# A change to a kernel

A Trainium2 kernel in raw Bass. Each change is traced through the code before it is run; then its result is given, and at the end why.

## The inputs

From the reference program:

~~~python
D_MODEL = 1024
BATCH = 1
SEQ = 256
DEPTH = 4
DEC_BATCH = 8
DEC_SEQ = 1
PAST_LEN = 1024
PAGE_SIZE = 128
N_MIXERS = 3
N_A = (DEPTH + 2) // 3
N_B = (DEPTH + 1) // 3
N_C = DEPTH // 3
EPS = 1e-6
F32 = jnp.float32
M_DINNER = 2 * D_MODEL
M_HEADDIM = 64
M_HEADS = M_DINNER // M_HEADDIM
M_GROUPS = 4
M_DSTATE = 128
M_CONV = 4
M_GN = M_GROUPS * M_DSTATE
M_CONV_DIM = M_DINNER + 2 * M_GN
M_PROJ = M_DINNER + M_CONV_DIM + M_HEADS
M_CHUNK = 128
N_HEADS = 16
HEAD_DIM = D_MODEL // N_HEADS
KV_HEADS = 4
HPG = N_HEADS // KV_HEADS
KV_DIM = KV_HEADS * HEAD_DIM
CMP_BLOCK = 32
CMP_STRIDE = 16
SEL_BLOCK = 64
SEL_TOPK = 16
WINDOW = 512
SEL_QBLK = 32
WIN_QBLK = 128
NSA_PROJ = N_HEADS * HEAD_DIM + 6 * KV_DIM + 3 * N_HEADS
SCALE = HEAD_DIM ** -0.5
REL_BUCKETS = 32
REL_MAX_DIST = 128
H_DK = 128
H_HEADS = D_MODEL // H_DK
H_DV = D_MODEL // H_HEADS
H_CHUNK = 32
MOE_GROUPS = 4
MOE_EPG = 4
MOE_EXPERTS = MOE_GROUPS * MOE_EPG
MOE_TOPK = 2
MOE_FF = 512
~~~

The reference program's inputs, by name, type and shape:

~~~text
x_prompt: float32 [1, 256, 1024]
x_sample: float32 [8, 1, 1024]
state_ssm: float32 [2, 8, 32, 64, 128]
state_conv: float32 [2, 8, 3, 3072]
cache_kv_cmp: float32 [1, 80, 128, 2, 4, 64]
cache_kv_sel: float32 [1, 80, 128, 2, 4, 64]
cache_kv_win: float32 [1, 8, 512, 2, 4, 64]
state_hgrn: float32 [1, 8, 8, 128, 128]
page_table: int32 [8, 8]
norm_g: float32 [4, 2, 1024]
rel_table: float32 [32, 16]
m_w_in: float32 [2, 1024, 5152]
m_conv_w: float32 [2, 4, 3072]
m_conv_b: float32 [2, 3072]
m_dt_bias: float32 [2, 32]
m_a_log: float32 [2, 32]
m_d: float32 [2, 32]
m_norm_g: float32 [2, 2048]
m_w_out: float32 [2, 2048, 1024]
n_w_in: float32 [1, 1024, 2608]
n_q_g: float32 [1, 64]
n_k_g: float32 [1, 3, 64]
n_cmp_pe: float32 [1, 2, 32, 64]
n_cmp_w1: float32 [1, 2, 2048, 64]
n_cmp_w2: float32 [1, 2, 64, 64]
n_w_out: float32 [1, 1024, 1024]
h_w_in: float32 [1, 1024, 4096]
h_lb: float32 [4, 1024]
h_norm_g: float32 [1, 128]
h_w_out: float32 [1, 1024, 1024]
moe_w_rg: float32 [4, 1024, 4]
moe_b_rg: float32 [4, 4]
moe_w_re: float32 [4, 1024, 16]
moe_b_re: float32 [4, 16]
moe_w1: float32 [4, 16, 1024, 512]
moe_w3: float32 [4, 16, 1024, 512]
moe_w2: float32 [4, 16, 512, 1024]
~~~

## The kernel

This version passes the check below. Parts that the changes do not touch are left out, as marked.

~~~python
import math
from contextlib import ExitStack, contextmanager
import numpy as np
import concourse.bass as bass
from concourse import mybir
ALU = mybir.AluOpType
ACT = mybir.ActivationFunctionType
AX = mybir.AxisListType
F32 = mybir.dt.float32
I32 = mybir.dt.int32
U32 = mybir.dt.uint32
D = 1024
LP = 256
NB = 8
T = LP + NB
KT = D // 128
# ... lines 17 to 19 left out
CI = DI // 128
NCH = 24
# ... lines 22 to 35 left out
NE = 16
FF = 512
CAP = 64
UNTAKEN = 1000
# ... lines 40 to 53 left out
def constants():
# ... lines 55 to 80 left out
    c["slot_no"] = np.tile(np.arange(2 * CAP) - UNTAKEN * 1.0, (128, 1))
# ... lines 82 to 88 left out
    off, at = {}, 0
# ... lines 90 to 110 left out
class Count:
    def __init__(self, sem, step=1):
        self.sem, self.step, self.n, self.start = sem, step, 0, 0
        self.turn = 0
    def one(self):
        self.n += self.step
        return self.sem, self.step
    def of(self, i, per, k):
        return self.sem, i * (per * self.step) + (self.start + k * self.step)
    def now(self):
        return self.sem, self.turn + self.n
    def at(self, k):
        return self.sem, self.start + k * self.step
# ... lines 124 to 131 left out
class Core:
    def __init__(self, nc, ctx):
        self.nc, self.ctx, self.counts, self.blocks = nc, ctx, {}, 0
        self.owned, self.spare, self.made = {}, {}, 0
        self.bank = [ctx.enter_context(nc.psum_tensor(f"bank{i}", [128, 512], F32)) for i in range(8)]
    def sb(self, name, shape, dt=F32, ctx=None):
        return (ctx or self.ctx).enter_context(self.nc.sbuf_tensor(name, shape, dt))
    def count(self, name, step=1):
        if name not in self.counts:
            self.counts[name] = Count(self.ctx.enter_context(self.nc.semaphore(name)), step)
        return self.counts[name]
    @contextmanager
    def own(self):
        def count(name, step=1, soft=False):
            if name not in self.owned:
                spare = self.spare.setdefault((step, soft), [])
                if spare:
                    c = spare.pop()
                else:
                    c = Count(self.ctx.enter_context(self.nc.semaphore(f"own_{self.made}")), step)
                    self.made += 1
                c.start, c.soft = c.n, soft
                self.owned[name] = c
            return self.owned[name]
        yield count
# ... lines 157 to 162 stand in the diff
            c.start = c.n
        with self.nc.Block(no_gpsimd_drain=True) as b:
# ... lines 165 to 167 left out
        self.core = core
# ... lines 169 to 203 left out
def build(nc, I, O):
    with ExitStack() as ctx:
        core = Core(nc, ctx)
        sb, count, bank = core.sb, core.count, core.bank
# ... lines 208 to 210 left out
        xT = sb("xT", [128, KT, T])
# ... lines 212 to 217 left out
        def cst(name):
            a, n = coff[name]
            return consts[:, a:a + n]
# ... lines 221 to 223 left out
        ident, ones = cst("ident"), cst("ones")
# ... lines 225 to 263 left out
            def link(ins):
                ins.then_inc(*c.one())
                eng.wait_ge(*c.now())
                return ins
# ... lines 268 to 374 left out
def ssd_layer(env, count, j, layer):
    (nc, core, I, O, W, cst, par, xT, uT, eps, scratch, linker, ident, ones, w_dt) = (
        env[k] for k in ("nc", "core", "I", "O", "W", "cst", "par", "xT", "uT", "eps", "scratch", "linker", "ident", "ones", "w_dt"))
    bank = core.bank
# ... lines 379 to 386 left out
    conv_begun, dec_added, conv_silu = count("conv_begun"), count("dec_added"), count("conv_silu")
# ... lines 388 to 420 left out
    with ExitStack() as st:
        def sb(name, shape, dt=F32):
            return core.sb(n + name, shape, dt, st)
# ... lines 424 to 456 left out
        with core.block() as block:
# ... lines 458 to 856 left out
            def _(dve):
# ... lines 858 to 880 left out
                def step(i):
# ... lines 882 to 895 left out
                def weigh(u):
# ... lines 897 to 901 left out
                    for out, r in ((xdt, 0), (xdd, 32)):
                        ins = nc.vector.tensor_tensor(out[:, u % 2].rearrange("p (h d) -> p h d", h=8), src,
# ... lines 904 to 919 left out
                def take_rows(u):
                    g = u // 2
                    dve.wait_ge(*rows_made.at(u + 1))
                    for i in range(4):
                        k = 4 * g + i
                        ins = nc.vector.scalar_tensor_tensor(out=xbc[:, k, chunk(u)], in0=xbc[:, k, chunk(u)], scalar=par("m_d", j * CI + k),
# ... lines 926 to 1007 left out
                for t in range(KT):
# ... lines 1009 to 1011 left out
                    nc.vector.tensor_tensor(xT[:, t], xT[:, t], part[t % 2], ALU.add).then_inc(*out_added.one())
# ... lines 1013 to 1015 left out
def moe(env, layer):
    (nc, core, I, O, W, cst, par, xT, uT, eps, scratch, linker, ident, ones) = (
        env[k] for k in ("nc", "core", "I", "O", "W", "cst", "par", "xT", "uT", "eps", "scratch", "linker", "ident", "ones"))
    count, bank = core.count, core.bank
    pe_done, act_done, dve_done = (count(n) for n in ("pe_done", "act_done", "dve_done"))
    n = f"e{layer}_"
    TT = 3
    tok0 = (T - 128, 0, 128)
    PAIR = 2 * CAP
    PAIRS = NE // 2
    FOUR = 4
    with ExitStack() as st:
        def sb(name, shape, dt=F32):
            return core.sb(n + name, shape, dt, st)
# ... lines 1030 to 1033 left out
        ahead = sb("ahead", [128, TT * 5, 4, 4])
# ... lines 1035 to 1037 left out
        taken = sb("taken", [128, TT + 1, NE])
        row = sb("row", [128, TT * NE])
# ... lines 1040 to 1048 stand in the diff
        halves = tuple((t, h) for t in range(TT) for h in range(2))
        mark = {}
# ... lines 1051 to 1064 left out
        def in_room(at, shape):
            size = math.prod(shape[1:])
            names = "abcd"[:len(shape) - 1]
            flat = room[0:shape[0], at:at + size]
            return flat.rearrange(f"p ({' '.join(names)}) -> p {' '.join(names)}", **dict(zip(names, shape[1:])))
# ... lines 1070 to 1072 left out
        w_row = in_room(0, [128, TT, 2, CAP])
        from_row = in_room(384, [PAIR, T])
        pos, base = sb("pos", [128, 2, NE]), sb("base", [128, TT, NE])
        held = sb("held", [128, 2, NE])
        spot, jump, bound = (sb(name, [128, 2, PAIRS]) for name in ("spot", "jump", "bound"))
        slot, weight = sb("slot", [128, TT, PAIRS]), sb("weight", [128, TT, PAIRS])
        from_prompt, from_last = sb("from_prompt", [128, 2, CAP]), sb("from_last", [128, 2, CAP], I32)
        xg = in_room(648, [128, EK, PAIR])
        sg = in_room(1672, [PAIR, FF])
        hg = in_room(2184, [PAIR, FF])
# ... lines 1083 to 1088 stand in the diff
            _, full, _, parts, fills = place(number(p, key))
            return full.sem, 16 * parts * (fills + 1)
# ... lines 1091 to 1099 left out
        gate_filled, up_filled, turned, down_filled = count("gate_filled"), count("up_filled"), count("turned"), count("down_filled")
        gathered, back_filled, weights_turned = count("gathered"), count("back_filled"), count("weights_turned")
# ... lines 1102 to 1107 stand in the diff
        norms = [{name: count(f"{name}_{way}") for name in ("x_squared", "x_norm_step")} for way in ("gathered", "dense")]
# ... lines 1109 to 1117 stand in the diff
            for c, total in (("x_squared", KT), ("x_norm_step", 4)):
                gathered_total[norms[0][c]] = dense_total[norms[1][c]] = total
        if layer == 3:
            for way, totals in zip(y_sent, (gathered_total, dense_total)):
                totals[way] = 16 * KT
        def store_y(act, sent, ended):
            for c in range(KT):
                act.wait_ge(*ended(c))
                act.dma_start(O["yT"][:, c], xT[:, c]).then_inc(*sent.one())
        def square_x(act, norm, b, ended):
            for c in range(KT):
                act.wait_ge(*ended(c))
                if c == 0:
                    nc.scalar.activation(x_rs[:, 0:1], eps[:, 0:1], ACT.Sqrt)
                nc.scalar.activation(x_sq[:, c], xT[:, c], ACT.Square).then_inc(*norm["x_squared"].one())
            act.wait_ge(*norm["x_norm_step"].at(1))
            nc.scalar.activation(x_rs[:], bank[b][:, 0:env["QT4"]], ACT.Sqrt, bias=eps[:, 0:1], scale=1.0 / D).then_inc(*norm["x_norm_step"].one())
        def sum_x(pe, norm, b):
# ... lines 1136 to 1138 left out
            mm.then_inc(*norm["x_norm_step"].one())
            env["keep_warm"](ones, xT[:, 0], 2)
            pe.wait_ge(*norm["x_norm_step"].at(3))
            env["spread_quarters"](x_rs[:]).then_inc(*norm["x_norm_step"].one())
        def norm_x(dve, norm):
            dve.wait_ge(*norm["x_norm_step"].at(2))
            nc.vector.reciprocal(x_rs[:], x_rs[:]).then_inc(*norm["x_norm_step"].one())
        def only(norm, *names):
            return tuple(norm[name] for name in names) if layer < 3 else ()
        def stored(way):
            return (y_sent[way],) if layer == 3 else ()
        def leave(eng, totals, counts):
            for c in counts:
                eng.sem_inc(c.sem, totals[c])
        with core.block() as block:
# ... lines 1154 to 1164 left out
            def _(dve):
                link = linker(dve, dve_done)
                TTn = nc.vector.tensor_tensor
# ... lines 1168 to 1188 left out
                link(nc.vector.tensor_reduce(top[:], sets, AX.X, ALU.max))
                link(TTn(ex[:].rearrange("p t g e -> p (t g) e"), sets, top[:].rearrange("p (a o) -> p a o", o=1).to_broadcast([128, TT * 5, 4]), ALU.subtract))
# ... lines 1191 to 1193 left out
                                                    in1=bank[0][:, 0:TT * NE], op0=ALU.mult, op1=ALU.add))
                first, second = slice(0, PAIRS), slice(PAIRS, NE)
# ... lines 1196 to 1206 stand in the diff
                        nc.vector.tensor_tensor(mask[:], numbers, bound, ALU.is_ge).then_inc(*to_row_ready.one())
                def save_places():
# ... lines 1209 to 1212 left out
                def free_places(done):
# ... lines 1214 to 1221 left out
                    link(nc.vector.scalar_tensor_tensor(out=bound[:], in0=spot[:], scalar=-float(CAP), in1=bound[:], op0=ALU.add, op1=ALU.is_ge))
                    link(TTn(bound[:], bound[:], held[:, :, second], ALU.mult))
                    link(TTn(spot[:], spot[:], jump[:], ALU.add))
                    link(TTn(spot[:], spot[:], bound[:], ALU.add))
                    link(TTn(jump[:], taken[:, 1:TT, first], taken[:, 1:TT, second], ALU.add))
                    link(nc.vector.scalar_tensor_tensor(out=spot[:], in0=jump[:], scalar=2.0 * UNTAKEN, in1=spot[:], op0=ALU.mult, op1=ALU.add))
# ... lines 1228 to 1233 stand in the diff
                                            places.to_broadcast([128, NE, NB]), ALU.is_equal).then_inc(*first_rows.one())
                def add_decode(h, p):
                    few = xg[:, 4 * h:4 * h + 4].rearrange("p k (e r) -> p k e r", e=2)[:, :, :, 0:NB]
                    decode = x_dec[:, 4 * h:4 * h + 4].rearrange("p k (e q) r -> p k e (q r)", e=2)[:, :, :, bass.ds(p * NB, NB)]
                    nc.vector.tensor_tensor(few, few, decode, ALU.add).then_inc(*xg_ready.one())
                def fill_first(h):
                    nc.vector.tensor_copy(xg[:, 4 * h:4 * h + 4], bank[X[h]][:].rearrange("p (k r) -> p k r", k=4)).then_inc(*xg_copied.one())
                    dve.wait_ge(*xg_copied.now())
                    add_decode(h, 0)
                def fill(p):
                    def spread(mask):
                        return mask[:].rearrange("p (o e) r -> p o (e r)", o=1).to_broadcast([128, 4, PAIR])
                    dve.wait_ge(*to_row_ready.now())
                    for h in range(2):
                        dve.wait_ge(*gathered.of(p, 2, 3 + h))
                        nc.vector.tensor_tensor(xg[:, 4 * h:4 * h + 4], bank[Y[h]][:].rearrange("p (k r) -> p k r", k=4), spread(from_prompt), ALU.mult) \
                            .then_inc(*xg_copied.one())
                    for h in range(2):
                        dve.wait_ge(*xg_copied.now())
                        nc.vector.tensor_copy(v[:, 0, 7:8], v[:, 0, 5:6])
                        nc.vector.copy_predicated(xg[:, 4 * h:4 * h + 4], spread(from_last), bank[X[h]][:].rearrange("p (k r) -> p k r", k=4)) \
                            .then_inc(*xg_copied.one())
# ... lines 1256 to 1262 stand in the diff
                    link = linker(dve, done)
                    dve.wait_ge(*act_done.at(8))
                    chosen = taken[:, 0:TT].rearrange("p t (g e) -> p t g e", g=4)
                    link(TTn(rank[:, :, 1:5], ex[:, :, 1:5], chosen, ALU.mult))
                    link(nc.vector.tensor_reduce(one(3), rank[:, :, 1:5].rearrange("p t g e -> p t (g e)"), AX.X, ALU.add))
                    link(nc.vector.tensor_reduce(one(4), ex[:, :, 0], AX.X, ALU.add))
                    link(nc.vector.scalar_tensor_tensor(out=one(3), in0=one(3), scalar=1.0, in1=one(4), op0=ALU.max, op1=ALU.mult))
                    link(nc.vector.reciprocal(one(3), one(3)))
# ... lines 1271 to 1278 stand in the diff
                    dve.wait_ge(*gate_ready.of(p, 1, 1))
# ... lines 1280 to 1287 stand in the diff
                        dve.sem_inc(*x_added.one())
                    for h in range(2):
                        dve.wait_ge(*dec_gathered.at(1 + h))
                        nc.vector.tensor_copy(x_dec[:, 4 * h:4 * h + 4].rearrange("p k e r -> p k (e r)"),
                                              bank[DEC[h]][:].rearrange("p (k c) -> p k c", k=4)).then_inc(*dec_kept.one())
                        dve.wait_ge(*dec_kept.at(1 + h))
                        dve.wait_ge(*gathered.at(1 + h))
# ... lines 1295 to 1300 stand in the diff
                    pair(PAIRS - 1, True)
                    if layer < 3:
                        norm_x(dve, norms[0])
                    leave(dve, dense_total, (h_used, weighted, y_used, combT_ready, comb_made, *only(norms[1], "x_norm_step")))
                    return told
                def dense_program():
# ... lines 1307 to 1316 left out
                    with dve.Fori(0, PAIRS // FOUR) as turn, weighted.each(turn, 8 * FOUR, PAIRS // FOUR), h_used.each(turn, 8 * FOUR, PAIRS // FOUR), \
                            y_used.each(turn, 16 * FOUR, PAIRS // FOUR):
                        for p, j in ((p, j) for p in range(FOUR) for j in range(2)):
                            cb = combb[:, bass.ds(turn * FOUR + (p + PAIRS * j), 1)].rearrange("p e t -> p (e t)")
                            for f in range(4):
                                dve.wait_ge(*silu_done.of(turn, 8 * FOUR, 8 * p + 4 * j + f + 1))
# ... lines 1323 to 1325 left out
                            for c in range(8):
                                dve.wait_ge(*y_filled.of(turn, 16 * FOUR, 16 * p + 8 * j + c + 1))
                                if c == 7:
                                    for h in range(2):
                                        dve.sem_inc(*free_of(p, ("moe_w2", h, j)))
# ... lines 1331 to 1337 stand in the diff
                link(nc.vector.tensor_scalar(crowded[:], most[0:1], CROWDED_FROM + 0.5, None, ALU.is_gt))
# ... lines 1339 to 1352 left out
            def _(pe):
# ... lines 1354 to 1362 left out
                nc.tensor.matmul(bank[0][:, 0:(TT + 1) * NE], cst("earlier"), at, start=True, stop=False)
# ... lines 1364 to 1368 left out
                def gather_first(h):
# ... lines 1370 to 1382 stand in the diff
                        mm = nc.tensor.matmul(bank[DEC[h]][:, 128 * c:128 * c + 128], u_nat[:, 0, 4 * h + c], to_first[:].rearrange("p e r -> p (e r)"),
                                              start=True, stop=True)
                    mm.then_inc(*dec_gathered.one())
                def pair(p, last):
                    for h in range(2):
                        pe.wait_ge(*xg_ready.of(p, 2, h + 1))
                        for name, b in (("moe_w1", GATE), ("moe_w3", UP)):
# ... lines 1390 to 1396 stand in the diff
                                    mm = nc.tensor.matmul(bank[b][CAP * j:CAP * j + CAP, :], xg[:, EK // 2 * h + k, CAP * j:CAP * j + CAP],
                                                          rows_of(p, key)[:, k], start=(h + k == 0), stop=(h == 1 and k == EK // 2 - 1))
                                    if k == EK // 2 - 1 and not (h == 1 and j == 1):
# ... lines 1400 to 1420 stand in the diff
                            key = ("moe_w2", f // 2, j)
                            mm = nc.tensor.matmul(bank[Y[c]][CAP * j:CAP * j + CAP, :], hT[:, f, CAP * j:CAP * j + CAP],
# ... lines 1423 to 1428 left out
                    for f in range(2):
                        for c in range(2):
                            if f == 0 and not last:
                                pe.wait_ge(*xg_copied.of(p, 4, 3 + c))
# ... lines 1433 to 1435 left out
                    for c in range(2):
# ... lines 1437 to 1452 stand in the diff
                def gathered_program():
# ... lines 1454 to 1456 left out
                    for p in range(PAIRS - 1):
                        pair(p, False)
                    ahead = pair(PAIRS - 1, True)
# ... lines 1460 to 1463 left out
                def dense_program():
# ... lines 1465 to 1476 left out
                    with pe.Fori(0, PAIRS // FOUR) as turn, h_filled.each(turn, 8 * FOUR, PAIRS // FOUR), y_filled.each(turn, 16 * FOUR, PAIRS // FOUR):
                        for p, j in ((p, j) for p in range(FOUR) for j in range(2)):
# ... lines 1479 to 1481 left out
                            for f in range(4):
                                pe.wait_ge(*h_used.of(turn, 8 * FOUR, 8 * p + 4 * j + f + 1))
# ... lines 1484 to 1489 left out
                            pe.wait_ge(*h_used.of(turn, 8 * FOUR, 2 + 8 * p + 4 * j + 4))
                            for c in range(8):
                                pe.wait_ge(*y_used.of(turn, 16 * FOUR, 16 * p + 8 * j + c + 1))
# ... lines 1493 to 1495 left out
                                                          start=(f == 0), stop=(f == 3))
# ... lines 1497 to 1503 stand in the diff
                    gather_decode(h)
# ... lines 1505 to 1509 left out
                with nc.body(usual, valid_engines=[mybir.EngineType.PE]):
                    ahead = gathered_program()
# ... lines 1512 to 1517 left out
            def _(act):
                nc.scalar.activation(one(6), turned_logits[:, :, 32:33], ACT.Sqrt, bias=eps[:, 0:1], scale=1.0 / D).then_inc(*act_done.one())
                act.wait_ge(*mark["roots"])
                for q, (t, h) in enumerate(halves):
                    if q >= 2:
                        act.wait_ge(*pe_done.at(q - 1))
                    nc.scalar.activation(u_nat[:, t].rearrange("t k (c i) -> t c i k", c=KT)[:, 4 * h:4 * h + 4],
                                         bank[TURN[t][h]][:].rearrange("t (c i k) -> t c i k", c=4, k=EK), ACT.Copy,
# ... lines 1526 to 1553 stand in the diff
                    act.wait_ge(*combT_ready.at(2))
                    act.dma_start(d_comb, combT[:]).then_inc(*comb_spread.one())
                    for k in range(EK):
                        act.wait_ge(*u_turned.at(k + 1))
                        nc.scalar.activation(uT[:, k], bank[4 + k % 4][:, 0:T], ACT.Copy).then_inc(*u_copied.one())
                    act.wait_ge(*comb_spread.now())
                    act.dma_start(combb[:], d_comb.rearrange("(o e) t -> o e t", o=1).to_broadcast([128, NE, T])).then_inc(*comb_spread.one())
                    with act.Fori(0, PAIRS // FOUR) as turn, silu_done.each(turn, 8 * FOUR, PAIRS // FOUR):
                        for p, j in ((p, j) for p in range(FOUR) for j in range(2)):
                            for f in range(4):
                                act.wait_ge(*h_filled.of(turn, 8 * FOUR, 8 * p + 4 * j + f + 1))
# ... lines 1565 to 1568 left out
                                act.wait_ge(*weighted.of(turn, 8 * FOUR, 8 * p + 4 * j + f + 1))
# ... lines 1570 to 1579 left out
                with nc.body(usual, valid_engines=[mybir.EngineType.Activation]):
                    ahead = gathered_program()
# ... lines 1582 to 1589 left out
def nsa_layer(env, count):
    (nc, core, I, O, W, cst, par, xT, uT, eps, scratch, linker, ident, ones) = (
        env[k] for k in ("nc", "core", "I", "O", "W", "cst", "par", "xT", "uT", "eps", "scratch", "linker", "ident", "ones"))
    shared, bank = core.count, core.bank
# ... lines 1594 to 1598 left out
    tile_filled, tile_taken, squared, sums_made = count("tile_filled"), count("tile_taken"), count("squared"), count("sums_made")
    rooted, root_inv, root_spread, normed = count("rooted"), count("root_inv"), count("root_spread"), count("normed")
    tables_made, tables_kept, pe_folded = count("tables_made"), count("tables_kept"), count("pe_folded")
    whole_in = [count(f"whole_in{b}", 16) for b in range(3)]
    cmp_filled, half_kept, hidden, hid_done = count("cmp_filled"), count("half_kept"), count("hidden"), count("hid_done")
    kc_made, vc_made, kc_squared, kc_sums = count("kc_made"), count("vc_made"), count("kc_squared"), count("kc_sums")
    vc_kept, kc_root, kc_spread, kc_normed = count("vc_kept"), count("kc_root"), count("kc_spread"), count("kc_normed")
    q_blocked, part_used, scores_made, rows_kept = count("q_blocked"), count("part_used"), count("scores_made"), count("rows_kept")
# ... lines 1607 to 1615 left out
        count(n) for n in ("vrep_done", "kcp_done", "q_turned", "c_filled", "c_dve", "c_exped", "c_turned", "c_kept"))
# ... lines 1617 to 1622 left out
    with ExitStack() as layer:
        def sb(name, shape, dt=F32, ctx=layer):
            return core.sb("n_" + name, shape, dt, ctx)
# ... lines 1626 to 1648 left out
        with ExitStack() as st:
# ... lines 1650 to 1700 left out
            def load_part(eng, n):
                b, half = seq_of(n), n // (2 * NB)
# ... lines 1703 to 1728 left out
            with core.block() as block:
# ... lines 1730 to 1963 left out
                def _(pe):
# ... lines 1965 to 2105 left out
                    def prompt_cmp_scores():
                        pe.wait_ge(*kcp_done.at(4))
                        pe.wait_ge(*q_turned.at(2))
                        for t in range(2):
                            for hd in range(16):
                                p, h, g2 = hd // 8, hd % 8 // 2, hd % 2
                                rows = slice(64 * g2, 64 * g2 + 64)
# ... lines 2113 to 2219 left out
                def _(act):
# ... lines 2221 to 2235 left out
                    def half(k):
# ... lines 2237 to 2248 left out
                    nc.scalar.activation(rsT[0:16], bank[5][0:16, 0:T], ACT.Sqrt, bias=eps[0:16, 1:2], scale=1.0).then_inc(*rooted.one())
                    nc.scalar.activation(rsT[32:40], bank[5][32:40, 0:T], ACT.Sqrt, bias=eps[32:40, 0:1], scale=1 / 64).then_inc(*rooted.one())
                    act.wait_ge(*tables_kept.at(1))
# ... lines 2252 to 2258 left out
                    nc.scalar.activation(kcr[:], bank[6][:], ACT.Sqrt, bias=eps[:, 0:1], scale=1 / 64).then_inc(*kc_root.one())
# ... lines 2260 to 2278 left out
                    nc.scalar.activation(kk[:, 2], bank[2][0:64, 0:64], ACT.Sqrt, bias=eps[0:64, 0:1], scale=1 / 64).then_inc(*kk_root.one())
                    act.wait_ge(*mark["shifted"])
                    nc.scalar.activation(sc, sc, ACT.Exp).then_inc(*c_exped.one())
                    for t in range(2):
# ... lines 2283 to 2288 stand in the diff
        uses = ["vT0", "vT1"] + [f"P{u}{x}" for u in range(m) for x in range(UNITS[u // 2][0] + 1)]
        use_no = {name: q for q, name in enumerate(uses)}
# ... lines 2291 to 2297 left out
        with ExitStack() as st:
# ... lines 2299 to 2303 left out
            with core.block() as block:
# ... lines 2305 to 2350 left out
                def _(pe):
# ... lines 2352 to 2356 left out
                    def scores(u):
# ... lines 2358 to 2361 left out
                        for h in range(2):
                            for g2 in range(2):
                                rows = slice(64 * g2, 64 * g2 + 64)
# ... lines 2365 to 2415 left out
                def _(act):
                    def exps(u):
                        t = UNITS[u // 2][0]
                        act.wait_ge(*added.at(4 * u + 4))
                        for g2 in range(2):
                            for h in range(2):
                                sh = s[:, u % 4, g2, h, 0:128 * (t + 1)]
                                k = 2 * g2 + h
                                ins = nc.scalar.activation(sh, sh, ACT.Exp, bias=stt[:, u % 4, 0, k:k + 1], accum_out=stt[:, u % 4, 1, k:k + 1])
# ... lines 2425 to 2508 left out
    (nc, core, I, O, W, cst, par, xT, uT, eps, scratch, linker, ident, ones) = (
        env[k] for k in ("nc", "core", "I", "O", "W", "cst", "par", "xT", "uT", "eps", "scratch", "linker", "ident", "ones"))
    bank = core.bank
# ... lines 2512 to 2528 left out
    o_squared, o_sums, o_root, o_gated, root_spread, o_normed = (count("o_squared"), count("o_sums"), count("o_root"), count("o_gated"),
                                                                 count("root_spread"), count("o_normed"))
# ... lines 2531 to 2538 left out
        def sb(name, shape, dt=F32):
            return core.sb("h_" + name, shape, dt, st)
# ... lines 2541 to 3080 left out
    I = {k: nc.dram_tensor("in_" + k, a.shape, mybir.dt.from_np(a.dtype), kind="ExternalInput").ap() for k, a in arrays.items()}
# ... lines 3082 to 3085 left out
~~~

## The check

Each version is built for the chip and then run in the instruction-level simulator with its race detector on. The run must end, and the outputs must be finite and agree with the reference within bounds. A version can fail by a data race, a semaphore race, a deadlock, NaN or inf, wrong values, a read of memory that it has not written, or a refusal by the build. The simulator fills memory that was never written with NaN and refuses most reads of bytes that still belong to an earlier tile.

## Change 1, to the kernel above

~~~diff
--- before.py
+++ after.py
@@ -157,6 +157,10 @@
         for c in self.owned.values():
             self.spare[c.step, c.soft].append(c)
         self.owned = {}
+    def retire(self, *names):
+        for name in names:
+            c = self.owned.pop(name)
+            self.spare[c.step, c.soft].append(c)
     @contextmanager
     def block(self):
         for c in list(self.counts.values()) + list(self.owned.values()):
@@ -1040,9 +1044,10 @@
         most = sb("most", [128, 1])
         crowded = sb("crowded", [1, 1], mybir.dt.int32)
         u_nat = sb("u_nat", [128, TT, EK, 128])
-        to_row = sb("to_row", [128, TT, 2, CAP])
+        to_row = sb("to_row", [128, 2, TT, 2, CAP])
         to_first = sb("to_first", [128, NE, NB])
-        room = sb("room", [128, 6144])
+        room = sb("room", [128, 6280])
+        turner, dec_to, dec_sum = sb("turner", [128, 128 + 2 * PAIRS]), sb("dec_to", [128, PAIRS, 32]), sb("dec_sum", [128, D // 4])
         def one(c):
             return v[:, :, c:c + 1]
         turned_logits = bank[1][:, 0:64 * TT].rearrange("p (t c) -> p t c", t=TT)
@@ -1083,6 +1088,14 @@
         hT = in_room(2696, [128, EF, PAIR])
         yg = in_room(3208, [PAIR, D])
         x_dec = in_room(4232, [128, EK, NE, NB])
+        turns, yg_dec, yg_far = in_room(0, [PAIR, 320]), in_room(1672, [PAIR, D]), in_room(5256, [PAIR, D])
+        BACK = 128 + 2 * PAIRS
+        def back_to(t):
+            return turns[:, BACK * (t - 1):BACK * (t - 1) + 128]
+        def weight_in(t, p):
+            a = BACK * (t - 1) + 128 + PAIRS * (t - 1) + p
+            return turns[:, a:a + 1]
+        back_dec = turns[:, 2 * BACK:2 * BACK + 32]
         GATE, UP, HT, SPARE, Y, X = 0, 1, 2, 3, (4, 5), (6, 7)
         DEC, TURN = (HT, SPARE), ((HT, SPARE), X, Y)
         def full_at(p, key):
@@ -1102,6 +1115,7 @@
         gate_ready, hT_ready, yg_ready, from_row_ready = count("gate_ready"), count("hT_ready"), count("yg_ready"), count("from_row_ready")
         hg_ready, xg_ready, x_added, w_row_ready = count("hg_ready"), count("xg_ready"), count("x_added"), count("w_row_ready")
         to_row_ready, first_rows, comb_done = count("to_row_ready"), count("first_rows"), count("comb_done")
+        dec_made, dec_added = count("dec_made"), count("dec_added")
         dec_gathered, dec_kept, xg_copied = count("dec_gathered"), count("dec_kept"), count("xg_copied")
         comb_made = count("comb_made")
         y_sent = [count("out_sent", 16), count("misc_dma", 16)]
@@ -1109,9 +1123,10 @@
         dense_total = {h_filled: 4 * NE, y_filled: 8 * NE, comb_turned: 1, silu_done: 4 * NE, h_used: 4 * NE + 2, weighted: 4 * NE + 2,
                        y_used: 8 * NE + 4, combT_ready: 2, comb_spread: 32, u_turned: EK, u_copied: EK, comb_made: 6}
         gathered_total = {gate_filled: PAIRS, up_filled: PAIRS, turned: PAIRS, down_filled: 2 * PAIRS, gathered: 2 * PAIRS,
-                          back_filled: KT * PAIRS, weights_turned: PAIRS, gate_ready: PAIRS, hT_ready: PAIRS, yg_ready: 2 * PAIRS,
-                          from_row_ready: PAIRS, hg_ready: PAIRS, xg_ready: 2 * PAIRS, x_added: KT * PAIRS + 4, w_row_ready: PAIRS,
-                          to_row_ready: 3 * (PAIRS - 1), comb_done: 6 + 16, dec_kept: 2, xg_copied: 2 + 4 * (PAIRS - 1)}
+                          back_filled: 4 * (PAIRS - 1) + KT, weights_turned: PAIRS, gate_ready: PAIRS, hT_ready: PAIRS,
+                          yg_ready: 6 * (PAIRS - 1) + 2, dec_made: PAIRS, dec_added: PAIRS,
+                          from_row_ready: PAIRS, hg_ready: PAIRS, xg_ready: 2 * PAIRS, x_added: 4 + 4 * (PAIRS - 1) + KT, w_row_ready: 1,
+                          to_row_ready: 1 + 3 * (PAIRS - 1), comb_done: 6 + 16 + 5, dec_kept: 2, xg_copied: 2 + 4 * (PAIRS - 1)}
         if layer < 3:
             x_sq = u_nat[:].rearrange("p t k i -> p (t k i)")[:, 0:KT * T].rearrange("p (k t) -> p k t", k=KT)
             x_rs = sb("x_rs", [128, env["QT4"]])
@@ -1196,11 +1211,13 @@
                 rows = row[:].rearrange("p (t e) -> p t e", t=TT)
                 def rows_to_first(ready):
                     place_of = row[:].rearrange("p (t e q) -> p t e q", t=TT, e=2)[:, :, :, 0:1]
-                    nc.vector.tensor_tensor(to_row[:], cst("slot_no")[:, 0:CAP].rearrange("p (a b r) -> p a b r", a=1, b=1).to_broadcast([128, TT, 2, CAP]),
+                    nc.vector.tensor_tensor(to_row[:, 1], cst("slot_no")[:, 0:CAP].rearrange("p (a b r) -> p a b r", a=1, b=1).to_broadcast([128, TT, 2, CAP]),
                                             place_of.to_broadcast([128, TT, 2, CAP]), ALU.is_equal).then_inc(*ready.one())
                 def rows_to(p):
-                    nc.vector.tensor_tensor(to_row[:].rearrange("p t e r -> p t (e r)"), cst("slot_no").rearrange("p (o r) -> p o r", o=1).to_broadcast([128, TT, PAIR]),
+                    nc.vector.tensor_tensor(to_row[:, p % 2].rearrange("p t e r -> p t (e r)"), cst("slot_no").rearrange("p (o r) -> p o r", o=1).to_broadcast([128, TT, PAIR]),
                                             slot[:, :, bass.ds(p, 1)].to_broadcast([128, TT, PAIR]), ALU.is_equal).then_inc(*to_row_ready.one())
+                    if p == 0:
+                        return
                     numbers = cst("slot_no")[:, 0:CAP].rearrange("p (o r) -> p o r", o=1).to_broadcast([128, 2, CAP])
                     for mask, k in ((from_prompt, 0), (from_last, 1)):
                         bound = base[:, k].rearrange("p (e q) -> p e q", e=2)[:, :, bass.ds(p, 1)].to_broadcast([128, 2, CAP])
@@ -1228,6 +1245,12 @@
                     link(nc.vector.scalar_tensor_tensor(out=slot[:], in0=rows[:, :, second], scalar=float(CAP), in1=rows[:, :, first], op0=ALU.add, op1=ALU.min))
                     link(TTn(slot[:, 1:TT], slot[:, 1:TT], spot[:], ALU.min))
                     link(TTn(weight[:], comb[:, :, first], comb[:, :, second], ALU.add))
+                    link(nc.vector.tensor_copy(turner[:, 0:128], ident))
+                    link(nc.vector.tensor_copy(turner[:, 128:128 + PAIRS], weight[:, 1]))
+                    link(nc.vector.tensor_copy(turner[:, 128 + PAIRS:], weight[:, 2]))
+                    link(nc.vector.memset(dec_to[:], 0.0))
+                    link(TTn(dec_to[:, :, 0:NB], ident[:, 128 - NB:128].rearrange("p (o b) -> p o b", o=1).to_broadcast([128, PAIRS, NB]),
+                             weight[:, 0].rearrange("p (a o) -> p a o", o=1).to_broadcast([128, PAIRS, NB]), ALU.mult))
                 def first_places():
                     places = row[:, 0:NE].rearrange("p (e o) -> p e o", o=1)
                     nc.vector.tensor_tensor(to_first[:], cst("slot_no")[:, 0:NB].rearrange("p (o r) -> p o r", o=1).to_broadcast([128, NE, NB]),
@@ -1256,7 +1279,7 @@
                         dve.wait_ge(*xg_copied.now())
                         add_decode(h, p + 1)
                 def rows_from(p):
-                    nc.vector.tensor_tensor(w_row[:].rearrange("p t e r -> p t (e r)"), to_row[:].rearrange("p t e r -> p t (e r)"),
+                    nc.vector.tensor_tensor(w_row[:].rearrange("p t e r -> p t (e r)"), to_row[:, p % 2].rearrange("p t e r -> p t (e r)"),
                                             weight[:, :, bass.ds(p, 1)].to_broadcast([128, TT, PAIR]), ALU.mult).then_inc(*w_row_ready.one())
                     dve.wait_ge(*w_row_ready.now())
                 def combine(done):
@@ -1271,8 +1294,9 @@
                     link(TTn(comb[:].rearrange("p t (g e) -> p t g e", g=4), rank[:, :, 1:5],
                              one(3).rearrange("p t (o e) -> p t o e", o=1).to_broadcast([128, TT, 4, 4]), ALU.mult))
                 def pair(p, last):
-                    rows_from(p)
-                    if not last:
+                    if last:
+                        rows_from(p)
+                    else:
                         rows_to(p + 1)
                     dve.wait_ge(*up_filled.of(p, 1, 1))
                     dve.sem_inc(*free_of(p, ("moe_w3", 1, 1)))
@@ -1280,8 +1304,24 @@
                     nc.vector.tensor_tensor(hg[:], sg[:], bank[UP][:], ALU.mult).then_inc(*hg_ready.one())
                     if not last:
                         fill(p)
+                        for i, b in enumerate((GATE, UP, HT, SPARE)):
+                            dve.wait_ge(*back_filled.at(4 * p + i + 1))
+                            nc.vector.tensor_tensor(xT[:, 2 * i:2 * i + 2, 0:LP], xT[:, 2 * i:2 * i + 2, 0:LP], bank[b][:].rearrange("p (c t) -> p c t", c=2),
+                                                    ALU.add).then_inc(*x_added.one())
+                        dve.wait_ge(*dec_made.at(p + 1))
+                        made = bank[Y[0]][:, 0:D // 4]
+                        if p == 0:
+                            nc.vector.tensor_copy(dec_sum[:], made).then_inc(*dec_added.one())
+                        else:
+                            dve.wait_ge(*dec_added.at(p))
+                            nc.vector.tensor_tensor(dec_sum[:], dec_sum[:], made, ALU.add).then_inc(*dec_added.one())
+                        return
+                    dve.wait_ge(*dec_made.at(PAIRS))
+                    nc.vector.tensor_tensor(xT[:, :, LP:T], xT[:, :, LP:T], bank[X[0]][:, 0:KT * NB].rearrange("p (c b) -> p c b", c=KT),
+                                            ALU.add).then_inc(*dec_added.one())
+                    dve.wait_ge(*dec_added.at(PAIRS))
                     for c in range(KT):
-                        dve.wait_ge(*back_filled.of(p, KT, c + 1))
+                        dve.wait_ge(*back_filled.at(4 * p + c + 1))
                         nc.vector.tensor_tensor(xT[:, c], xT[:, c], bank[(GATE, UP, HT, SPARE)[c % 4]][:, 0:T], ALU.add).then_inc(*x_added.one())
                 def gathered_program():
                     for _ in range(4):
@@ -1295,6 +1335,8 @@
                         fill_first(h)
                     combine(comb_done)
                     free_places(comb_done)
+                    dve.wait_ge(*comb_done.now())
+                    rows_to(0)
                     for p in range(PAIRS - 1):
                         pair(p, False)
                     told = dve.mark_branch_hint_location()
@@ -1331,7 +1373,7 @@
                                 nc.vector.tensor_tensor(xT[:, c], xT[:, c], bank[4 + c % 4][:, 0:T], ALU.add).then_inc(*y_used.one())
                     if layer < 3:
                         norm_x(dve, norms[1])
-                    leave(dve, gathered_total, (hg_ready, xg_ready, x_added, w_row_ready, to_row_ready, comb_done, dec_kept, xg_copied, *only(norms[0], "x_norm_step")))
+                    leave(dve, gathered_total, (hg_ready, xg_ready, x_added, w_row_ready, to_row_ready, comb_done, dec_added, dec_kept, xg_copied, *only(norms[0], "x_norm_step")))
                 first_places()
                 rows_to_first(first_rows)
                 link(nc.vector.tensor_reduce(most[:], bank[0][:, TT * NE:(TT + 1) * NE], AX.X, ALU.max))
@@ -1370,13 +1412,14 @@
                     for c in range(4):
                         for t in (1, 2):
                             mm = nc.tensor.matmul(bank[X[h]][:, PAIR * c:PAIR * c + PAIR], u_nat[:, t, 4 * h + c],
-                                                  to_row[:, t].rearrange("p e r -> p (e r)"), start=(t == 1), stop=(t == 2))
+                                                  to_row[:, 1, t].rearrange("p e r -> p (e r)"), start=(t == 1), stop=(t == 2))
                     if c == 3:
                         mm.then_inc(*gathered.one())
-                def gather(h):
+                def gather(p, h):
                     for t, b in ((1, Y[h]), (2, X[h])):
                         for c in range(4):
-                            mm = nc.tensor.transpose(bank[b][:, PAIR * c:PAIR * c + PAIR], u_nat[:, t, 4 * h + c], to_row[:, t].rearrange("p e r -> p (e r)"))
+                            mm = nc.tensor.transpose(bank[b][:, PAIR * c:PAIR * c + PAIR], u_nat[:, t, 4 * h + c],
+                                                     to_row[:, p % 2, t].rearrange("p e r -> p (e r)"))
                     mm.then_inc(*gathered.one())
                 def gather_decode(h):
                     for c in range(4):
@@ -1390,7 +1433,7 @@
                             for j in range(2):
                                 pe.wait_ge(*full_at(p, (name, h, j)))
                             if h == 0:
-                                pe.wait_ge(*x_added.of(p, KT, 1 if b == GATE else 2))
+                                pe.wait_ge(*x_added.at(4 * p + (1 if b == GATE else 2)))
                             for k in range(EK // 2):
                                 for j in range(2):
                                     key = (name, h, j)
@@ -1400,21 +1443,40 @@
                                         mm.then_inc(*free_of(p, key))
                             if h == 1:
                                 mm.then_inc(*(gate_filled if b == GATE else up_filled).one())
-                    pe.wait_ge(*w_row_ready.of(p, 1, 1))
-                    pe.wait_ge(*x_added.of(p, KT, 4))
-                    for t in range(TT):
-                        mm = nc.tensor.transpose(bank[SPARE][:, tok0[t]:tok0[t] + 128], w_row[:, t].rearrange("p e r -> p (e r)"), ident)
+                    pe.wait_ge(*x_added.at(4 * p + 4))
+                    if last:
+                        pe.wait_ge(*w_row_ready.at(1))
+                        for t in range(TT):
+                            mm = nc.tensor.transpose(bank[SPARE][:, tok0[t]:tok0[t] + 128], w_row[:, t].rearrange("p e r -> p (e r)"), ident)
+                    else:
+                        if p == 0:
+                            pe.wait_ge(*comb_done.at(6 + 16 + 5))
+                        pe.wait_ge(*to_row_ready.at(3 * p + 1))
+                        for t in (1, 2):
+                            nc.tensor.matmul(bank[SPARE][:, BACK * (t - 1):BACK * t], to_row[:, p % 2, t].rearrange("p e r -> p (e r)"), turner[:],
+                                             start=True, stop=True)
+                        mm = nc.tensor.matmul(bank[SPARE][:, 2 * BACK:2 * BACK + 32], to_row[:, p % 2, 0].rearrange("p e r -> p (e r)"), dec_to[:, p],
+                                              start=True, stop=True)
                     mm.then_inc(*weights_turned.one())
-                    if not last:
-                        pe.wait_ge(*to_row_ready.of(p, 3, 1))
-                        gather(0)
+                    if last:
+                        pe.wait_ge(*dec_added.at(PAIRS - 1))
+                        for c in range(KT):
+                            rows = slice(32 * (c // 2), 32 * (c // 2) + 32)
+                            mm = nc.tensor.matmul(bank[X[0]][:, NB * c:NB * c + NB], dec_sum[rows, 128 * (c % 2):128 * (c % 2) + 128],
+                                                  ident[rows, 32 * (c // 2):32 * (c // 2) + NB], start=True, stop=True)
+                        mm.then_inc(*dec_made.one())
+                    else:
+                        pe.wait_ge(*to_row_ready.at(3 * p + 2))
+                        if p:
+                            pe.wait_ge(*dec_added.at(p))
+                        gather(p + 1, 0)
                     pe.wait_ge(*hg_ready.of(p, 1, 1))
-                    pe.wait_ge(*x_added.of(p, KT, 3))
+                    pe.wait_ge(*x_added.at(4 * p + 3))
                     for f in range(EF):
                         mm = nc.tensor.transpose(bank[HT][:, PAIR * f:PAIR * f + PAIR], hg[:, f:FF:EF], ident)
                     mm.then_inc(*turned.one())
                     if not last:
-                        gather(1)
+                        gather(p + 1, 1)
                     pe.wait_ge(*hT_ready.of(p, 1, 1))
                     def down(f, c):
                         for j in range(2):
@@ -1437,16 +1499,31 @@
                         for f in (2, 3):
                             mm = down(f, c)
                         mm.then_inc(*down_filled.one())
-                    ahead = None
-                    if last:
-                        pe.addr_align(256, max_nops=8)
-                        ahead = pe.mark_branch_hint_location()
+                    if not last:
+                        pe.wait_ge(*from_row_ready.at(p + 1))
+                        for i, b in enumerate((GATE, UP, HT, SPARE)):
+                            if i % 2 == 0:
+                                pe.wait_ge(*yg_ready.at(6 * p + 2 + 3 * (i // 2)))
+                            pe.wait_ge(*x_added.at(4 * p + i + 1))
+                            for c in (2 * i, 2 * i + 1):
+                                for t, rows in ((1, yg), (2, yg_far)):
+                                    o = LP * (c % 2) + 128 * (t - 1)
+                                    mm = nc.tensor.transpose(bank[b][:, o:o + 128], rows[:, 128 * c:128 * c + 128], back_to(t))
+                            mm.then_inc(*back_filled.one())
+                        pe.wait_ge(*yg_ready.at(6 * p + 6))
+                        for g in range(4):
+                            mm = nc.tensor.matmul(bank[Y[0]][32 * g:32 * g + 32, 0:D // 4], back_dec, yg_dec[:, D // 4 * g:D // 4 * g + D // 4],
+                                                  start=True, stop=True)
+                        mm.then_inc(*dec_made.one())
+                        return
+                    pe.addr_align(256, max_nops=8)
+                    ahead = pe.mark_branch_hint_location()
                     for c in range(KT):
                         if c % 4 == 0:
-                            pe.wait_ge(*yg_ready.of(p, 2, 1 + c // 4))
+                            pe.wait_ge(*yg_ready.at(6 * p + 1 + c // 4))
                         if c == 0:
-                            pe.wait_ge(*from_row_ready.of(p, 1, 1))
-                        pe.wait_ge(*x_added.of(p, KT, c + 1))
+                            pe.wait_ge(*from_row_ready.at(p + 1))
+                        pe.wait_ge(*x_added.at(4 * p + c + 1))
                         nc.tensor.matmul(bank[(GATE, UP, HT, SPARE)[c % 4]][:, 0:T], yg[:, 128 * c:128 * c + 128],
                                          from_row[:], start=True, stop=True).then_inc(*back_filled.one())
                     return ahead
@@ -1497,7 +1574,7 @@
                                 mm.then_inc(*y_filled.one())
                     if layer < 3:
                         sum_x(pe, norms[1], 1)
-                    leave(pe, gathered_total, (gate_filled, up_filled, turned, down_filled, gathered, back_filled, weights_turned))
+                    leave(pe, gathered_total, (gate_filled, up_filled, turned, down_filled, gathered, back_filled, weights_turned, dec_made))
                 pe.wait_ge(*first_rows.at(1))
                 pe.wait_ge(*act_done.at(3))
                 for h in range(2):
@@ -1526,28 +1603,38 @@
                                          scale=v[:, t, 5:6]).then_inc(*act_done.one())
                 act.wait_ge(*mark["exponents"])
                 nc.scalar.activation(ex[:], ex[:], ACT.Exp).then_inc(*act_done.one())
-                def pair(p):
+                def pair(p, last):
                     act.wait_ge(*gate_filled.of(p, 1, 1))
                     act.sem_inc(*free_of(p, ("moe_w1", 1, 1)))
                     nc.scalar.activation(sg[:], bank[GATE][:], ACT.Silu).then_inc(*gate_ready.one())
                     act.wait_ge(*weights_turned.of(p, 1, 1))
-                    nc.scalar.activation(from_row[:], bank[SPARE][:, 0:T], ACT.Copy).then_inc(*from_row_ready.one())
+                    if last:
+                        nc.scalar.activation(from_row[:], bank[SPARE][:, 0:T], ACT.Copy).then_inc(*from_row_ready.one())
+                    else:
+                        nc.scalar.activation(turns[:], bank[SPARE][:, 0:320], ACT.Copy).then_inc(*from_row_ready.one())
                     act.wait_ge(*turned.of(p, 1, 1))
                     nc.scalar.activation(hT[:], bank[HT][:].rearrange("p (f r) -> p f r", f=EF), ACT.Copy).then_inc(*hT_ready.one())
                     for c in range(2):
                         act.wait_ge(*down_filled.of(p, 2, c + 1))
                         if c == 1:
                             act.sem_inc(*free_of(p, ("moe_w2", 1, 1)))
-                        nc.scalar.activation(yg[:, 512 * c:512 * c + 512], bank[Y[c]][:], ACT.Copy).then_inc(*yg_ready.one())
+                        half = slice(512 * c, 512 * c + 512)
+                        if last:
+                            nc.scalar.activation(yg[:, half], bank[Y[c]][:], ACT.Copy).then_inc(*yg_ready.one())
+                        else:
+                            act.wait_ge(*from_row_ready.at(p + 1))
+                            nc.scalar.activation(yg[:, half], bank[Y[c]][:], ACT.Copy, scale=weight_in(1, p)).then_inc(*yg_ready.one())
+                            nc.scalar.activation(yg_far[:, half], bank[Y[c]][:], ACT.Copy, scale=weight_in(2, p)).then_inc(*yg_ready.one())
+                            nc.scalar.activation(yg_dec[:, half], bank[Y[c]][:], ACT.Copy).then_inc(*yg_ready.one())
                 def gathered_program():
                     for p in range(PAIRS - 1):
-                        pair(p)
+                        pair(p, False)
                     ahead = act.mark_branch_hint_location()
-                    pair(PAIRS - 1)
+                    pair(PAIRS - 1, True)
                     if layer < 3:
-                        square_x(act, norms[0], 4, lambda c: x_added.at(4 + KT * (PAIRS - 1) + c + 1))
+                        square_x(act, norms[0], 4, lambda c: x_added.at(4 * PAIRS + c + 1))
                     else:
-                        store_y(act, y_sent[0], lambda c: x_added.at(4 + KT * (PAIRS - 1) + c + 1))
+                        store_y(act, y_sent[0], lambda c: x_added.at(4 * PAIRS + c + 1))
                     leave(act, dense_total, (silu_done, comb_spread, u_copied, *only(norms[1], "x_squared"), *stored(1)))
                     return ahead
                 def dense_program():
@@ -2283,6 +2370,7 @@
                         act.wait_ge(*c_turned.at(t + 1))
                         nc.scalar.copy(p32T[:, t].rearrange("p g q -> p (g q)"), bank[1 + t][:]).then_inc(*c_kept.one())
             W.used += used_slots
+        core.retire("squared", "rooted", "root_inv", "root_spread", "normed", "tables_made", "tables_kept", "pe_folded", "scores_made", "hidden")
         UNITS = [(t, p, br) for t, p in ((1, 0), (1, 1), (0, 0), (0, 1)) for br in range(2)]
         n = len(UNITS)
         m = 2 * n
~~~

### Trace

1. The diff in order.
 - `retire` is added: it pops owned counts back into `spare`.
 - `to_row` gains a leading 2. `room` goes 6144 to 6280. `turner` [128,144], `dec_to` [128,8,32] and `dec_sum` [128,256] are new.
 - New room views: `turns` 0..320, `yg_dec` 1672..2696, `yg_far` 5256..6280.
 - New semaphores `dec_made` and `dec_added`; totals altered for `back_filled`, `yg_ready`, `x_added`, `w_row_ready`, `to_row_ready`, `comb_done`.
 - DVE: `rows_to` by parity, five more links in `free_places`, `rows_to(0)`, a 256-wide add into `xT`, decode sums in `dec_sum`.
 - PE: `gather(p, h)`, matmuls into SPARE, transposes back into GATE/UP/HT/SPARE, decode matmuls into Y[0] and X[0].
 - ACT: `turns` copy, three scaled copies per half, new `x_added` thresholds.
 - NSA: ten counts retired between its first two blocks.

2. Totals, PAIRS = 8.
 - `x_added`: 4 + 7·4 + 8 = 40, and the dict gives 4+28+8.
 - `back_filled`: 28+8.
 - `yg_ready`: 7·6+2 = 44.
 - `to_row_ready`: 1 for `rows_to(0)` (it returns at `if p == 0`), then 7·3, total 22.
 - `comb_done`: copy, copy, copy, memset, TTn add 5.
 - `dec_made` and `dec_added`: 7+1 each, equal to PAIRS. The dense `leave` lists on PE and DVE name them. The totals close.

3. Room layout. `xg` 648..1672, `sg` 1672..2184, `hg` 2184..2696, `hT` ..3208, `yg` ..4232, `x_dec` 4232..5256 (8·16·8 = 1024), `yg_far` 5256..6280. Nothing leaves the room. Among the gathered program's views, the overlaps are `turns` with `w_row`, and `yg_dec` with `sg` and `hg`.

4. Can ACT write `yg_dec` while `sg` or `hg` is still read? DVE reads `sg` before `hg_ready`; PE waits that, transposes `hg` and increments `turned`; ACT waits `turned`, then `down_filled`. Safe. In the other direction, PE reads `yg_dec` of pair p before it issues the gate matmuls of p+1; the Trainium skill's TensorE page says matmuls complete in program order, so `gate_filled` covers that read before ACT writes `sg`. DVE writes `hg` only after `gate_ready`. Closed.

5. `turns` against `w_row`. The only `rows_from` is at p = 7. DVE ended pair 6 with `dve.wait_ge(*dec_made.at(p + 1))`, that is 7, which follows all PE reads of `turns`. ACT's scale reads precede `yg_ready` 6·6+6 = 42, which PE waited for. The `turns` write of p+1 waits `weights_turned`, issued after pair p's reads. ACT reads its own copy only after `from_row_ready.at(p + 1)`.

6. `to_row` parity. `gather_first` reads plane 1. DVE waits `gathered.at(1+h)` before `rows_to(1)` writes plane 1. Pair p writes plane (p+1)%2, last read by the SPARE matmuls of pair p-1; `dec_made.at(p)` was waited for. PE thresholds: p=0 weights wait 1 (`rows_to(0)`) and gather waits 2; p=3 weights wait 10 = 1+3·3, gather 11, the first increment of `rows_to(4)`. `rows_from(7)` reads plane 1, written by `rows_to(7)`, whose count `fill(6)` waited for. Ordered.

7. SPARE at p=0: `x_added` starts with four free increments, and `DEC` includes HT and SPARE. Could PE overwrite the decode rows unread? `pe.wait_ge(*comb_done.at(6 + 16 + 5))` is met only after DVE's `x_dec` copies, `combine` and `free_places`. HT waits `hg_ready`, later still. That wait also covers `turner` and `dec_to`. Closed.

8. SPARE columns. BACK = 144; outputs are 0..144, 144..288, 288..320, within 512 fp32. `weight_in(1,p)` is 128+p, `weight_in(2,p)` is 280+p, `back_dec` 288..320. Each matmul starts its own group and never accumulates, so clearing bits costs nothing. `dec_to` is memset, so columns 8..31 are zero, not NaN.

9. Back transposes, middle trip p=3: `x_added.at(13+i)` is the read of the same bank in pair 2 (4+8+i+1). Bank i=0 holds chunks 0,1; `yg_ready.at(20)` is `yg` and `yg_far` of half 0; i=2 waits 23, both of half 1. The decode matmul waits 24. Before these, GATE and UP readers are behind `hg_ready`, SPARE behind `from_row_ready`, HT behind `hT_ready`. DVE's two-chunk view of 512 columns is 2·256 = 2·LP. Last pair: c=0 waits 29, c=4 waits 33, the first add of that pair.

10. Values. Does a transpose by `back_to(t)` put the right slot at each token? `turner` is identity, so `back_to` is `to_row` transposed. Untaken tokens carry zero `comb`, so their slot's scale is zero and a shared slot adds nothing. Prompt tiles t=1,2 cover columns 0..255 once; t=0 begins at token 136, so its partitions 120..127 are the decode tokens, exactly `ident[:, 128 - NB:128]`. `slot` for p=0 agrees with `rows_to_first` for taken rows: first at r, second at 64+r. How `spot` is first formed is left out.

11. Decode sum. Y[0] rows 32g hold d in 256g..256g+255; all four quadrants are written, so `dec_sum` is fully defined. The write waits `yg_ready` 6p+6, after ACT's reads; fill's read preceded `down` by `xg_copied`. The next `gather` into Y[0] waits `dec_added.at(p)`. The last pair waits 7 and takes `dec_sum[rows, ...]` with g = c//2: chunk c lands at columns 8c..8c+8 of X[0]. X[0] was last read by `fill(6)`, ahead of `xg_ready`.

12. These eight matmuls use K=32 at partitions 0, 32, 64, 96 and all write bank X[0]. Is that a collision? The Trainium skill's PSUM page warns that different row tiles may not write one bank × quadrant at once, and measures an error at 4 or more columns on the chip; here there are 8. No wait separates c=1 from c=2. The columns are disjoint, the engine is one queue and the products are complete groups, so the data are right under program order. Whether the simulator models overlap of row tiles is not settled by the code. This stays a real doubt for hardware.

13. Hang check: DVE pair p posts `hg_ready`, then `fill` waits gathers that PE issues before or just after `turned`; PE's `down` waits only the Y reads of `fill`; ACT needs `down_filled` and `from_row_ready`; DVE then waits `back_filled` and `dec_made`. PE at p+1 waits counts DVE posts beforehand. No cycle.

14. `xT` on DVE: pair p+1's add waits `back_filled`, which PE posted after `x_added` of pair p, so the read-after-write is ordered. The decode add is waited for by `dec_added.at(PAIRS)`. ACT's 33+c follows all of it.

15. `retire`: the reused count takes `c.start = c.n`, and the block boundary lies between uses. The printed second-block lines use `added` and no retired name; the rest are left out. SBUF growth is 1536+544+576+1024+1024 = 4704 bytes per partition; the total cannot be formed.

16. Nothing printed fails. The riskiest new access is the `yg_dec` overlay of `sg`/`hg`, closed by `act.wait_ge(*turned.of(p, 1, 1))` and PE order into `gate_filled`. Remaining doubts are the row tiles in X[0], as a bank conflict, and unseen users of the retired counts. The forecast is a pass.

Verdict before the run: it passes the check (chance of passing: 79 in 100).

### Result

The version failed with a data race.

~~~text
PsumBankConflict: PSUM bank conflict (core 0): PE WRITE(bank6) and the earlier PE WRITE(bank6) both use PSUM bank 6, partitions 0-31, and nothing orders them: the earlier instruction is PE instruction #1437 and engine PE is only synchronized with PE instructions through #1400. PSUM collision: two Tensor Engine matmuls from different row tiles (stationary operands at SBUF partitions 0 and 32, tiling mode 32x128) write the same PSUM bank quadrant (partitions 0-127 and 0-127) without ordering. The PE array runs different row tiles of one tiling mode concurrently; on trn2 this is NRT error 1004 (PSUM_COLLISION) at 4 or more fp32 columns per matmul and silently wrong sums at 1-2 columns.
Prior Instruction I-4542 :  PE Matmult out=[dt.float32@bank6_set+8:[[512, 128], [1, 8]]] in=[dt.float32@consts_set:[[1559, 32], [1, 8]], dt.float32@e0_dec_sum_set+128:[[256, 32], [1, 128]]] start_tensor_calc=True stop_tensor_calc=True tile_size=(32, 128) tile_position=(0, 0) 
Current Instruction I-4543 :  PE Matmult out=[dt.float32@bank6_set+16:[[512, 128], [1, 8]]] in=[dt.float32@consts_set+49920:[[1559, 32], [1, 8]], dt.float32@e0_dec_sum_set+8192:[[256, 32], [1, 128]]] start_tensor_calc=True stop_tensor_calc=True tile_size=(32, 128) tile_position=(32, 0) 
~~~

## Trying a fix

Step 12 found it: bank6 is `bank[X[0]]`, I-4542 (+8, `dec_sum` +128) is c=1 and I-4543 (+16, +8192 = 32·256) is c=2, row tiles 0 and 32. One full-height row tile suffices: the zeros of `ident` select the rows, without extra banks or waits.

~~~diff
--- before.py
+++ after.py
@@ -1462,7 +1462,6 @@
                         pe.wait_ge(*dec_added.at(PAIRS - 1))
                         for c in range(KT):
-                            rows = slice(32 * (c // 2), 32 * (c // 2) + 32)
-                            mm = nc.tensor.matmul(bank[X[0]][:, NB * c:NB * c + NB], dec_sum[rows, 128 * (c % 2):128 * (c % 2) + 128],
-                                                  ident[rows, 32 * (c // 2):32 * (c // 2) + NB], start=True, stop=True)
+                            mm = nc.tensor.matmul(bank[X[0]][:, NB * c:NB * c + NB], dec_sum[:, 128 * (c % 2):128 * (c % 2) + 128],
+                                                  ident[:, 32 * (c // 2):32 * (c // 2) + NB], start=True, stop=True)
                         mm.then_inc(*dec_made.one())
                     else:
~~~

All eight matmuls now contract 128 partitions, so queue order suffices between their writes. Column 32g+b of `ident` picks row 32g+b of `dec_sum`; the other rows add zero, since all 128 are written and finite. Counts, waits and space stay as they were. The risk is a later fault hidden behind this one, in the last pair's tail or among the retired counts of the attention layer, whose users are partly left out. Chance of passing: 84 in 100.

The patched version passed the check.

The run confirms that full-height contraction removes the bank conflict, and that nothing hidden behind it fails this check; the patched version was not run on a chip. The patch cures the fault: all eight matmuls share one row tile, so queue order is enough, and no wait is added. The decode path of the change stays.

## Why change 1 failed

The deciding rule is in the Trainium skill's PSUM page: row tiles of one tiling mode may not write one bank × quadrant at the same time, and software must order them. Disjoint columns do not help. With 8 columns per matmul, error 1004 is to be expected on a chip; this kernel was not run on one. Before the change, decode tokens went through the matmuls of `yg` with `from_row`, which contract all 128 partitions.

The trace in hindsight. Step 12 reached the right place and even the right pair: "No wait separates c=1 from c=2." It then set the finding aside with "the engine is one queue and the products are complete groups, so the data are right under program order". The step kept the collision as "a real doubt for hardware", but that program order holds between the writes of two row tiles was assumed. The page that the step cites names two such writes as a collision whatever their columns, and the step had counted 8. Disjoint columns and complete groups answer accumulation, which was not the hazard.

The printed `rows` slice, the single target `bank[X[0]]` and the unbroken loop were enough to predict the collision on a chip; that the simulator models it is known only from the result. The check has its race detector on, and the result reports this bank conflict as a data race. Step 16's "Nothing printed fails" is therefore false, and it ranked the `yg_dec` overlay, which step 4 had closed, above an open collision. Step 1's "three scaled copies per half" is also false: `yg` and `yg_far` are scaled, and `yg_dec` is copied without a scale. The counts `x_added` 40, `yg_ready` 44, `to_row_ready` 22 and the growth of 4704 bytes recompute correctly, and the patched version leaves them unchanged.

To carry over. When a change slices a matmul's contraction into partition groups, such as those starting at 0, 32, 64 and 96, check that different row tiles of one tiling mode do not write the same PSUM bank and quadrant without a wait; disjoint columns and one issuing queue do not order them.
